# A change to a kernel

A Trainium2 kernel in raw Bass. Each change is traced through the code before it is run; then its result is given, and at the end why.

## The inputs

From the reference program:

~~~python
D_MODEL = 2048
BATCH = 1
SEQ = 256
DEPTH = 1
GRID_W = 64
MIX_WIDTH = D_MODEL
NA_WIDTH = D_MODEL // 4
NA_HEAD_DIM = 64
NA_HEADS = NA_WIDTH // NA_HEAD_DIM
NA_WIN_ROWS = 8
NA_WIN_COLS = 16
RW_WIDTH = 3 * D_MODEL // 8
RW_HEAD_DIM = 64
RW_HEADS = RW_WIDTH // RW_HEAD_DIM
DECAY_LORA = 64
ICLR_LORA = 64
GATE_LORA = 128
RET_WIDTH = MIX_WIDTH - NA_WIDTH - RW_WIDTH
RET_HEAD_DIM = 128
RET_HEADS = RET_WIDTH // RET_HEAD_DIM
RET_CHUNK = 128
NA_IN_COLS = 3 * NA_WIDTH
RW_IN_COLS = 3 * RW_WIDTH + 2 * DECAY_LORA + 2 * ICLR_LORA + GATE_LORA
RET_IN_COLS = 4 * RET_WIDTH
IN_COLS = NA_IN_COLS + RW_IN_COLS + RET_IN_COLS
D_FF = 4 * D_MODEL
NORM_EPS = 1e-6
LNX_EPS = 64e-5
kernel_name = 'hybrid_natten_rwkv7_retention_encoder'
_drawn_inputs = setup_inputs
def setup_inputs(seed: int = 0) -> dict:
    key = jax.random.key(seed)
    ks = jax.random.split(key, 24)
    f32 = jnp.float32
    def nrm(k, shape, scale):
        return jax.random.normal(k, shape, f32) * scale
    def gain(k, shape, base=1.0):
        return base + 0.05 * jax.random.normal(k, shape, f32)
    return {
        'x': nrm(ks[0], (BATCH, SEQ, D_MODEL), 1.0),
        'pre_mix_g': gain(ks[1], (DEPTH, D_MODEL)),
        'w_in': nrm(ks[2], (DEPTH, D_MODEL, IN_COLS), D_MODEL ** -0.5),
        'na_rpb': nrm(ks[3], (DEPTH, NA_HEADS, 2 * NA_WIN_ROWS - 1, 2 * NA_WIN_COLS - 1), 0.5),
        'rw_mu_prev': jax.random.uniform(ks[4], (DEPTH, RW_IN_COLS), f32, 0.0, 0.5),
        'rw_mu_next': jax.random.uniform(ks[5], (DEPTH, RW_IN_COLS), f32, 0.0, 0.5),
        'rw_w0': jax.random.uniform(ks[6], (DEPTH, 2, RW_WIDTH), f32, -4.0, 1.0),
        'rw_w2': nrm(ks[7], (DEPTH, 2, DECAY_LORA, RW_WIDTH), 0.5 * DECAY_LORA ** -0.5),
        'rw_a0': nrm(ks[8], (DEPTH, 2, RW_WIDTH), 0.5),
        'rw_a2': nrm(ks[9], (DEPTH, 2, ICLR_LORA, RW_WIDTH), 0.5 * ICLR_LORA ** -0.5),
        'rw_k_k': gain(ks[10], (DEPTH, RW_WIDTH), 0.85),
        'rw_k_a': gain(ks[11], (DEPTH, RW_WIDTH), 1.0),
        'rw_r_k': nrm(ks[12], (DEPTH, RW_HEADS, RW_HEAD_DIM), 0.1),
        'rw_g2': nrm(ks[13], (DEPTH, GATE_LORA, RW_WIDTH), GATE_LORA ** -0.5),
        'rw_lnx_g': gain(ks[14], (DEPTH, RW_WIDTH)),
        'rw_lnx_b': nrm(ks[15], (DEPTH, RW_WIDTH), 0.02),
        'w_out': nrm(ks[16], (DEPTH, MIX_WIDTH, D_MODEL), MIX_WIDTH ** -0.5),
        'post_mix_g': gain(ks[17], (DEPTH, D_MODEL)),
        'pre_mlp_g': gain(ks[18], (DEPTH, D_MODEL)),
        'w_up': nrm(ks[19], (DEPTH, D_MODEL, D_FF), D_MODEL ** -0.5),
        'w_down': nrm(ks[20], (DEPTH, D_FF, D_MODEL), D_FF ** -0.5),
        'post_mlp_g': gain(ks[21], (DEPTH, D_MODEL)),
    }
def setup_inputs(seed=0):
    import zlib
    import numpy as np
    out = dict(_drawn_inputs(seed))
    spreads = {}
    factors = {'rw_w2': 2.84, 'rw_k_k': 4.04, 'rw_lnx_b': 5.356}
    for name, (base, spread) in spreads.items():
        noise = np.random.default_rng([zlib.crc32(name.encode()), seed]).standard_normal(out[name].shape)
        drawn = base * np.exp(spread * noise) if base else spread * noise
        out[name] = __import__('jax').numpy.asarray(drawn.astype(out[name].dtype))
    for name, factor in factors.items():
        out[name] = (out[name] * factor).astype(out[name].dtype)
    return out
~~~

## The kernel

This version passes the check below. Parts that the changes do not touch are left out, as marked.

~~~python
from contextlib import ExitStack
import math
import numpy as np
import concourse.bass as bass
from concourse import mybir
ALU = mybir.AluOpType
ACT = mybir.ActivationFunctionType
F32 = mybir.dt.float32
F32R = mybir.dt.float32r
AX_X = mybir.AxisListType.X
ds = bass.ds
P = 128
T = 256
# ... lines 14 to 16 left out
NA_W, RW_W, RET_W = D // 4, 3 * D // 8, 3 * D // 8
NA_HEADS, NA_HD = NA_W // 64, 64
GRID_W, ROWS, WIN = 64, T // 64, 16
NA_T, RW_CT, RET_CT = 3 * NA_W // P, RW_W // P, RET_W // P
# ... lines 21 to 25 left out
C = 64
NC = T // C
LEVELS = [2, 4, 8, 16, 32]
EPS, LNX_EPS = 1e-6, 64e-5
DECAY = math.exp(-0.5)
UNIT = 2048
RAW = 4
# ... lines 33 to 54 left out
    half = np.arange(P) // C
    put("ones", (half[:, None] == half[None]).astype(np.float32))
    turn = np.zeros((P, P), np.float32)
# ... lines 58 to 76 left out
    off = np.stack([(j // (2 * m) == t // (2 * m)) & (j // m != t // m) for m in [1] + LEVELS], 1)
# ... lines 78 to 94 left out
def layer(nc, x, pre_mix_g, w_in, na_rpb, rw_mu_prev, rw_mu_next, rw_w0, rw_w2, rw_a0, rw_a2, rw_k_k, rw_k_a,
          rw_r_k, rw_g2, rw_lnx_g, rw_lnx_b, w_out, post_mix_g, pre_mlp_g, w_up, w_down, post_mlp_g,
          cst_d, decay_d, out):
    with ExitStack() as ctx:
        def sb(name, shape, dt=F32):
            return ctx.enter_context(nc.sbuf_tensor(name, shape, dt))
        def sem(name):
            return ctx.enter_context(nc.semaphore(name))
        raw = sb("raw", [P, RAW, UNIT])
# ... lines 104 to 111 left out
        small = sb("small", [P, 256])
        ARENA = 24640
        arena = sb("arena", [P, ARENA])
        psum = ctx.enter_context(nc.psum_tensor("psum", [P, 8, 512], F32))
        bank = [psum[:, b] for b in range(8)]
# ... lines 117 to 119 left out
        def vect(name):
            return vec[:, VEC[name][0]:VEC[name][1]]
        ident, ones, turn = const("ident"), const("ones"), const("turn")
        bm_mask = const("bm").rearrange("p (d e t) -> p d e t", d=2, e=2)
        lower = const("lower").rearrange("p (d j) -> p d j", d=2)
        off = const("off").rearrange("p (m t) -> p m t", t=C)
        eye = const("eye")
        keep = const("keep")
        def cut(at, *shape):
            n = int(np.prod(shape))
            assert at + n <= ARENA, (at, n)
            v = arena[:, at:at + n]
            names = "abcd"[:len(shape)]
            if len(shape) == 1:
                return v
            return v.rearrange(f"p ({' '.join(names)}) -> p {' '.join(names)}",
                               **{k: s for k, s in zip(names[1:], shape[1:])})
        zs = cut(0, RW_T, T)
        zr, zk, zv = zs[:, 0:RW_CT], zs[:, RW_CT:2 * RW_CT], zs[:, 2 * RW_CT:3 * RW_CT]
        z_wd, z_ad, z_gd = (zs[:, 3 * RW_CT + n] for n in range(3))
        a0_ = RW_T * T
        sig_w = cut(a0_, 2, RW_CT, T)
        rate = cut(a0_ + 3072, 2, RW_CT, T)
        kkn = cut(a0_ + 6144, RW_CT, T)
        L = a0_ + 7680
# ... lines 145 to 151 left out
        kk_sq = cut(L + 4 * RW_W, RW_CT, T)
        cs = cut(L, T)
        ce = cut(L + 256, T)
        e_inc = cut(L + 512, T)
        e_exc = cut(L + 768, T)
        e_inv = cut(L + 1024, T)
        kd = cut(L + 1280, 2, T)
# ... lines 159 to 177 stand in the diff
        y_rw = cut(a0_ + 6144, RW_CT, T)
        znr = cut(0, NA_T + RET_T, T)
# ... lines 180 to 182 left out
        bias = cut(L, NA_HEADS, TT, T)
# ... lines 184 to 204 left out
        s = {n: sem(n) for n in (
            "x_in", "consts_in", "vec_in", "lora_in", "g2_in", "bias_in", "flip_in", "decay_in", "gain_in", "x_again", "out_written",
            "ss_done", "ms_done", "sq_done", "rs_done", "xn_ready", "xt_done", "h_hi", "h_lo",
            "vec_t", "vec_ready", "coef_ready",
# ... lines 209 to 215 stand in the diff
            "bias_ready", "vna_done", "vna_ready", "k_copied", "q_ready", "sc_done", "mx_ready", "p_ready", "rinv_ready",
            "pt_done", "pt_ready", "o_done", "yq_ready", "yqt_done", "y_na_hi", "y_na_lo",
# ... lines 218 to 224 left out
        def stream(eng, first, count, convert, drain=None):
# ... lines 226 to 243 left out
        def raw_landed(eng, c, i):
            eng.wait_ge(raw_in[c % RAW], 16 * (i + c // RAW + 1))
        def link(eng, counter, name, ins):
            counter[0] += 1
            ins.then_inc(s[name], 1)
            eng.wait_ge(s[name], counter[0])
        def stand(eng, name, value, passed):
            eng.wait_ge(s[name], value)
# ... lines 252 to 257 stand in the diff
        @block.sync
        def _(sp):
            sp.dma_start(x_in, x[0].rearrange("(t p) d -> p t d", p=P)).then_inc(s["x_in"], 16)
            sp.dma_start(cst[:], cst_d).then_inc(s["consts_in"], 16)
            for name, v in (("g1", pre_mix_g), ("g2", pre_mlp_g), ("mup", rw_mu_prev), ("mun", rw_mu_next),
# ... lines 263 to 266 left out
                sp.dma_start(vstage[a:b, :], v.rearrange("l (t p) -> (l t) p", p=P)).then_inc(s["vec_in"], 16)
# ... lines 268 to 278 left out
            def columns(view, tile):
                return view[:, :, ds(tile * P, P)]
            def rows(view, tile):
                return view[:, ds(tile, 1), :].rearrange("p k c -> p (k c)")
            for n in range(RAW):
                fetch(n, 0, columns(w_in_v, NA_T + n), wait=False)
            with sp.Fori(0, (RW_T - 5) // 4) as i:
# ... lines 286 to 291 stand in the diff
            sp.wait_ge(s["y_rw_ready"], 1)
            for i in range(ROWS):
                half = GRID_W * (i % 2)
                for r in range(ROWS):
# ... lines 296 to 298 left out
                    sp.dma_start(dst, src).then_inc(s["bias_in"], 16)
            sp.dma_start(flip, decay_d[:, RET_CT * 3 * P:]).then_inc(s["flip_in"], 16)
# ... lines 301 to 324 left out
        def _(pool):
            step = [0]
            def nxt(ins):
                link(pool, step, "pool_step", ins)
# ... lines 329 to 331 left out
            pool.dma_start(w2s, rw_w2.rearrange("l d r c -> (l d r) c")).then_inc(s["lora_in"], 16)
# ... lines 333 to 361 stand in the diff
            win = const("win").unsqueeze(1).broadcast_to([P, TT * ROWS, GRID_W])
            for h in range(NA_HEADS):
                b_h = bias[:, h].rearrange("p t (r c) -> p (t r) c", c=GRID_W)
                pool.tensor_tensor(b_h, b_h, win, ALU.add).then_inc(s["bias_ready"], 1)
            pool.wait_ge(s["bank_free"], RW_PAIRS + NR_PAIRS)
            with pool.Fori(0, NA_T // 3) as i:
                stand(pool, "sc_done", i, "pool_passed")
                pool.tensor_copy(k_s, tile_of(znr, i + NA_T // 3)).then_inc(s["k_copied"], 1)
# ... lines 370 to 387 left out
        def _(dve):
            step = [0]
# ... lines 390 to 406 left out
            dve.tensor_scalar(small[:, 32:32 + RW_CT], vect("ka"), -1.0, 1.0, ALU.mult, ALU.add)
# ... lines 408 to 437 left out
            nxt(dve.reciprocal(kk_ss, kk_ss))
# ... lines 439 to 467 stand in the diff
                    dve.scalar_tensor_tensor(k_[:, :, 0:C], chunks(bn), -1.0, chunks(e_inv), ALU.mult, ALU.mult)
# ... lines 469 to 555 stand in the diff
            mean, rstd = small[:, 96:96 + N], small[:, 128:128 + N]
            wide = [P, N, C]
            nxt(dve.tensor_reduce(mean, y, AX_X, ALU.add))
            nxt(dve.tensor_scalar(mean, mean, -1.0 / C, None, ALU.mult))
            nxt(dve.tensor_tensor(y, y, mean.unsqueeze(2).broadcast_to(wide), ALU.add))
            nxt(dve.tensor_tensor(ysq, y, y, ALU.mult))
            nxt(dve.tensor_reduce(rstd, ysq, AX_X, ALU.add))
            dve.tensor_scalar(rstd, rstd, 1.0 / C, LNX_EPS, ALU.mult, ALU.add).then_inc(s["ln_ms"], 1)
# ... lines 564 to 578 left out
            base = step[0]
# ... lines 580 to 584 left out
                dve.tensor_reduce(top.rearrange("p (e t) -> p e t", e=2), scores, AX_X, ALU.max).then_inc(s["dve_step"], 1)
# ... lines 586 to 674 left out
        def _(act):
# ... lines 676 to 683 left out
            def split_h(gain):
                for k in range(KT):
                    act.wait_ge(s["xt_done"], gain[1] + k + 1)
                    act.activation(act_hi[:, k], bank[2 + k % 6][:, 0:T], ACT.Copy,
                                   scale=vect(gain[0])[:, k:k + 1]).then_inc(s["h_hi"], 1)
# ... lines 689 to 714 left out
            for n, (dst, bias_name) in enumerate(((sig_w, "w0"), (rate, "a0"))):
                for d in range(2):
                    for t in range(RW_CT):
# ... lines 718 to 720 left out
                        last = act.activation(dst[:, d, t], bank[2 + f % 6][:, (t % 2) * T:(t % 2 + 1) * T], ACT.Sigmoid,
                                              bias=vect(bias_name)[:, d * RW_CT + t:d * RW_CT + t + 1])
                        if t % 2:
                            last.then_inc(s["lora_free"], 1)
            act.wait_ge(s["lora_free"], 2 * RW_CT)
            act.sem_inc(s["gates_ready"], 2)
            for n in range(3):
                act.wait_ge(s["kk_summed"], n + 1)
# ... lines 729 to 772 stand in the diff
            for n in range(3):
                act.wait_ge(s["gate_done"], n + 1)
                act.activation(gate[:, 2 * n:2 * n + 2].rearrange("p a t -> p (a t)"), bank[2 + n], ACT.Copy).then_inc(
                    s["gate_ready"], 1)
            act.wait_ge(s["y_rw_ready"], 1)
            def to_znr(k, i):
                act.wait_ge(s["gemm_done"], 4 * i + (RW_T + 2 * k + 2))
                act.activation(znr[:, ds(4 * i + 2 * k, 2), :].rearrange("p a t -> p (a t)"), bank[(k + RW_PAIRS) % 2],
                               ACT.Copy).then_inc(s["bank_free"], 1)
# ... lines 782 to 853 left out
        def _(pe):
# ... lines 855 to 905 left out
            for n in range(3):
                pe.wait_ge(s["lora_free"], 7 + n)
                pe.matmul(bank[2 + n], ones, kk_sq[:, 2 * n:2 * n + 2].rearrange("p a t -> p (a t)"), start=True,
# ... lines 909 to 1006 stand in the diff
                    last = pe.matmul(bank[2 + n][:, (t % 2) * T:(t % 2 + 1) * T], g2s[:, t * P:(t + 1) * P], z_gd,
# ... lines 1008 to 1010 left out
            for t in range(RW_CT):
                for c in range(NC):
                    for e in range(2):
                        h, o = slice(e * C, e * C + C), slice((1 - e) * C, (2 - e) * C)
                        at = (t % 2) * T + c * C
# ... lines 1016 to 1132 left out
def kernel(**inputs):
# ... lines 1134 to 1139 left out
    args = [nc.dram_tensor(n, a.shape, mybir.dt.from_np(a.dtype), kind="ExternalInput").ap() for n, a in arrays.items()]
    args.append(nc.dram_tensor("out_x", (1, T, D), F32, kind="ExternalOutput").ap())
# ... lines 1142 to 1144 left out
~~~

## The check

Each version is built for the chip and then run in the instruction-level simulator with its race detector on. The run must end, and the outputs must be finite and agree with the reference within bounds. A version can fail by a data race, a semaphore race, a deadlock, NaN or inf, wrong values, a read of memory that it has not written, or a refusal by the build. The simulator fills memory that was never written with NaN and refuses most reads of bytes that still belong to an earlier tile. The race detector takes semaphore waits and drains, with what follows from them, as order. Queue order serves between TensorE's matmuls and transposes, except in the row-tile case below; on another engine it does not order a compute instruction's write after an earlier compute instruction's read, whatever the distance. It also counts as data races, when nothing orders them, two engines on one PSUM bank and 32-partition quadrant, reads included; two matmuls from different row tiles of one tiling mode into one bank and quadrant; and two Pool instructions in which different Q7 cores both read or both write the same 16 partitions, the cores being counted from each operand's start partition. A wait on an engine's compute instruction covers its earlier compute instructions. Most reads of SBUF or PSUM bytes last written under another tensor's name are refused, padding included.

## Change 1, to the kernel above

~~~diff
--- before.py
+++ after.py
@@ -159,19 +159,21 @@
         bn = cut(L + 1792, T)
         tmp = cut(L + 2048, T)
         zd = cut(L, 2 * NC, 2, C)
-        xbd = cut(L + 1024, 2 * NC, P)
-        p1s = cut(L + 2048, 2 * NC, C)
-        ar = cut(L + 2560, 2, NC, 3 * C)
-        bk = cut(L + 4096, 2, NC, 3 * C)
-        bms = cut(L + 5632, 4 * NC, P)
-        abd = cut(L + 7680, 2 * NC, P)
-        bkt = cut(L + 8704, 2, 2 * NC, C)
-        uv = cut(L + 9728, 2 * NC, 2, C)
-        gs = cut(L + 10752, 2, C)
-        state = cut(L + 10880, 2, C)
-        state_dec = cut(L + 11008, 2, C)
-        vst = cut(L + 11136, T)
-        ec = small[:, 16:24].rearrange("p (d c) -> p d c", d=2)
+        zt = cut(L + 1024, 2 * NC, C)
+        p1s = cut(L + 1536, 2 * NC, C)
+        bk = cut(L + 2304, 2, NC, 3 * C)
+        gs = cut(L + 3840, 2, C)
+        state = cut(L + 3968, 2, C)
+        state_dec = cut(L + 4096, 2, C)
+        vst = cut(L + 4224, T)
+        ar, bms, abd, bkt, uv, ec = [], [], [], [], [], []
+        for q, (mem, at) in enumerate(((arena, L + 4480), (raw[:].rearrange("p r n -> p (r n)"), 0))):
+            ar.append(mem[:, at:at + 1536].rearrange("p (d c n) -> p d c n", d=2, c=NC))
+            bms.append(mem[:, at + 1536:at + 3584].rearrange("p (n t) -> p n t", t=P))
+            abd.append(mem[:, at + 3584:at + 4608].rearrange("p (n t) -> p n t", t=P))
+            bkt.append(mem[:, at + 4608:at + 5632].rearrange("p (e n k) -> p e n k", e=2, k=C))
+            uv.append(mem[:, at + 5632:at + 6656].rearrange("p (n e v) -> p n e v", e=2, v=C))
+            ec.append(small[:, 16 + 8 * q:24 + 8 * q].rearrange("p (d c) -> p d c", d=2))
         gate = cut(a0_, RW_CT, T)
         g2s = cut(a0_ + 3072, RW_W)
         ysq = cut(L, RW_CT * NC, C)
@@ -209,7 +211,7 @@
             "hi_done", "lo_done", "gemm_done", "bank_free", "pad_free", "zs_ready",
             "gates_ready", "lora_done", "lora_free", "kk_raw", "kk_sqd", "kk_summed", "kk_root", "kk_ready",
             "cum_ready", "exp_ready", "kb_ready", "bonus_in", "kd_scaled", "kd_summed", "pool_passed", "act_passed", "v_copied", "tilde_ready", "bm_done", "a_done",
-            "bkt_done", "vb_done", "bm_ready", "a_ready", "bkt_ready", "vb_ready", "zd_ready", "t_done", "x_ready", "x_clear",
+            "bkt_done", "vb_done", "bm_ready", "a_ready", "bkt_ready", "vb_ready", "zd_ready", "t_done", "zt_ready", "p0_ready", "pe_passed",
             "p1_done", "v_part", "p1_ready", "q_done", "z_ready", "gy_done", "g_low", "g_high", "u_done", "u_low", "u_high",
             "s_done", "s_ready", "dec_ready", "y_done", "y_copied", "y_added", "rw_cleared",
             "ln_ms", "ln_root", "ln_ready", "gate_done", "gate_ready", "yt_done", "y_rw_ready",
@@ -252,6 +254,23 @@
             eng.sem_inc(s[passed], 1)
         def tile_of(view, i):
             return view[:, ds(i, 1), :].rearrange("p a t -> p (a t)")
+        def rw_tiles(eng, prepare, level, chunk):
+            def turn(t, p, first=False, last=False):
+                if not last:
+                    prepare(t, p)
+                for n in range(len(LEVELS)):
+                    pieces = chunk(t - 1, 1 - p, n) if not first and n < NC else None
+                    if not last:
+                        level(t, p, n, pieces)
+                    elif pieces:
+                        for piece in pieces:
+                            piece()
+            turn(0, 0, first=True)
+            with eng.Fori(0, (RW_CT - 2) // 2) as i:
+                turn(2 * i + 1, 1)
+                turn(2 * i + 2, 0)
+            turn(RW_CT - 1, 1)
+            turn(RW_CT, 0, last=True)
         def chunks(view):
             return view.rearrange("p (c t) -> p c t", t=C)
         RW_PAIRS, NR_PAIRS, UP_PAIRS = (RW_T + 1) // 2, (NA_T + RET_T) // 2, FF_T // 2
@@ -286,6 +305,7 @@
                 for k in range(4):
                     fetch(4 + k, i, columns(w_in_v, i * 4 + (NA_T + 4 + k)))
             fetch(RW_T - 1, 0, columns(w_in_v, NA_T + RW_T - 1))
+            sp.wait_ge(s["y_added"], 2 * RW_CT)
             with sp.Fori(0, NA_T // 4) as i:
                 for k in range(4):
                     fetch(RW_T + k, i, columns(w_in_v, i * 4 + k))
@@ -333,29 +353,32 @@
             pool.dma_start(a2s, rw_a2.rearrange("l d r c -> (l d r) c")).then_inc(s["lora_in"], 16)
             pool.wait_ge(s["lora_free"], 2 * RW_CT)
             pool.wait_ge(s["kk_ready"], 1)
-            pool.memset(abd, 0.0).then_inc(s["rw_cleared"], 1)
-            with pool.Fori(0, RW_CT) as i:
-                k_i = tile_of(zk, i)
-                for d in range(2):
-                    stand(pool, "kd_scaled", i * 2 + d + 1, "pool_passed")
+            for q in range(2):
+                pool.memset(abd[q], 0.0).then_inc(s["rw_cleared"], 1)
+            def prepare(t, p):
+                k_i = tile_of(zk, t)
+                for d in range(2):
+                    stand(pool, "kd_scaled", 2 * t + (d + 1), "pool_passed")
                     pool.tensor_tensor(kd[:, d], kd[:, d], k_i, ALU.mult).then_inc(s["pool_step"], 1)
                     if d == 1:
-                        stand(pool, "tilde_ready", i * 2 + 1, "pool_passed")
-                    rate_i = rate[:, d, ds(i, 1), :].rearrange("p a t -> p (a t)")
-                    pool.tensor_tensor(bn, tile_of(kkn, i), rate_i, ALU.mult).then_inc(s["kb_ready"], 1)
-                pool.wait_ge(s["pool_step"], i * 2 + 2)
+                        stand(pool, "tilde_ready", 2 * t + 1, "pool_passed")
+                    pool.tensor_tensor(bn, tile_of(kkn, t), tile_of(rate[:, d], t), ALU.mult).then_inc(s["kb_ready"], 1)
+                pool.wait_ge(s["pool_step"], 2 * t + 2)
                 pool.tensor_tensor(tmp, kd[:, 0], kd[:, 1], ALU.add).then_inc(s["kd_summed"], 1)
-                stand(pool, "vb_done", i, "pool_passed")
-                pool.tensor_copy(vst, tile_of(zv, i)).then_inc(s["v_copied"], 1)
-                stand(pool, "kd_summed", i + 1, "pool_passed")
-                stand(pool, "tilde_ready", i * 2 + 2, "pool_passed")
-                pool.memset(xbd, 0.0).then_inc(s["x_clear"], 1)
-                for n in (1, 2):
-                    stand(pool, "s_ready", i * 3 + n, "pool_passed")
+                stand(pool, "vb_done", t, "pool_passed")
+                pool.tensor_copy(vst, tile_of(zv, t)).then_inc(s["v_copied"], 1)
+            def level(t, p, n, pieces):
+                for piece in pieces or ():
+                    piece()
+            def chunk(b, q, n):
+                def decay_state():
+                    stand(pool, "s_ready", 3 * b + n, "pool_passed")
                     for d in range(2):
                         c = n if d == 0 else NC - 1 - n
-                        last = pool.tensor_scalar(state_dec[:, d], state[:, d], ec[:, d, c:c + 1], None, ALU.mult)
+                        last = pool.tensor_scalar(state_dec[:, d], state[:, d], ec[q][:, d, c:c + 1], None, ALU.mult)
                     last.then_inc(s["dec_ready"], 1)
+                return [decay_state] if n in (1, 2) else []
+            rw_tiles(pool, prepare, level, chunk)
             pool.wait_ge(s["ln_ms"], 1)
             pool.dma_start(g2s, rw_g2[0]).then_inc(s["g2_in"], 16)
             pool.wait_ge(s["bias_in"], 16 * ROWS * ROWS)
@@ -439,29 +462,27 @@
             dve.tensor_tensor(kkn, kkn, kk_ss, ALU.mult).then_inc(s["kk_ready"], 1)
             dve.wait_ge(s["kk_ready"], 1)
             dve.wait_ge(s["lora_free"], 2 * RW_CT)
-            dve.wait_ge(s["rw_cleared"], 1)
-            base = step[0]
-            with dve.Fori(0, RW_CT) as i:
-                kk_i, r_i, v_i = tile_of(kkn, i), tile_of(zr, i), tile_of(zv, i)
-                y_i = chunks(tile_of(zk, i))
-                for d in range(2):
-                    s_i = sig_w[:, d, ds(i, 1), :].rearrange("p a t -> p (a t)")
+            dve.wait_ge(s["rw_cleared"], 2)
+            def prepare(t, p):
+                kk_i, r_i, v_i = tile_of(kkn, t), tile_of(zr, t), tile_of(zv, t)
+                for d in range(2):
+                    s_i = tile_of(sig_w[:, d], t)
                     if d == 1:
-                        dve.wait_ge(s["exp_ready"], 6 * i + 3)
+                        dve.wait_ge(s["exp_ready"], 6 * t + 3)
                     dve.tensor_tensor_scan(cs, keep, s_i, 0.0, ALU.mult, ALU.add).then_inc(s["cum_ready"], 1)
-                    dve.wait_ge(s["cum_ready"], 5 * i + 2 * d + 1)
+                    dve.wait_ge(s["cum_ready"], 5 * t + (2 * d + 1))
                     if d == 0:
                         dve.tensor_tensor(ce, cs, s_i, ALU.subtract).then_inc(s["cum_ready"], 1)
                     else:
                         dve.tensor_tensor(chunks(ce), chunks(cs)[:, :, C - 1:C].broadcast_to([P, NC, C]), chunks(cs),
                                           ALU.subtract).then_inc(s["cum_ready"], 1)
-                        dve.wait_ge(s["cum_ready"], 5 * i + 4)
+                        dve.wait_ge(s["cum_ready"], 5 * t + 4)
                         dve.tensor_tensor(cs, ce, s_i, ALU.add).then_inc(s["cum_ready"], 1)
-                    dve.wait_ge(s["exp_ready"], 6 * i + 3 * d + 3)
-                    dve.wait_ge(s["kb_ready"], 2 * i + d + 1)
+                    dve.wait_ge(s["exp_ready"], 6 * t + (3 * d + 3))
+                    dve.wait_ge(s["kb_ready"], 2 * t + (d + 1))
                     last_t = C - 1 if d == 0 else 0
-                    dve.tensor_copy(ec[:, d], chunks(e_inc)[:, :, last_t])
-                    a_, k_ = ar[:, d], bk[:, d]
+                    dve.tensor_copy(ec[p][:, d], chunks(e_inc)[:, :, last_t])
+                    a_, k_ = ar[p][:, d], bk[:, d]
                     dve.tensor_tensor(a_[:, :, 0:C], chunks(kk_i), chunks(e_exc), ALU.mult)
                     dve.tensor_tensor(a_[:, :, C:2 * C], chunks(r_i), chunks(e_inc), ALU.mult)
                     dve.tensor_tensor(a_[C:P, :, 2 * C:3 * C], chunks(kk_i)[C:P], chunks(e_exc)[C:P], ALU.mult)
@@ -469,87 +490,105 @@
                     dve.tensor_tensor(k_[:, :, C:2 * C], chunks(kd[:, d]), chunks(e_inv), ALU.mult)
                     dve.scalar_tensor_tensor(k_[C:P, :, 2 * C:3 * C], chunks(bn)[C:P], -1.0, chunks(e_inv)[C:P],
                                              ALU.mult, ALU.mult).then_inc(s["tilde_ready"], 1)
-                dve.wait_ge(s["kd_summed"], i + 1)
-                dve.scalar_tensor_tensor(tmp, tmp, vect("rk")[:, ds(i, 1)], r_i, ALU.mult, ALU.mult).then_inc(
+                dve.wait_ge(s["kd_summed"], t + 1)
+                dve.scalar_tensor_tensor(tmp, tmp, vect("rk")[:, ds(t, 1)], r_i, ALU.mult, ALU.mult).then_inc(
                     s["bonus_in"], 1)
-                dve.wait_ge(s["vb_done"], i + 1)
-                uv_d = uv.rearrange("p (d c) e v -> p d c e v", d=2)
-                v_ps = bank[5][:, 0:T].rearrange("p (c v) -> p c v", v=C)
-                for d in range(2):
-                    dve.tensor_copy(uv_d[C:P, d, :, 0, :], v_ps[C:P])
-                    dve.tensor_copy(uv_d[0:C, d, :, 1, :], v_ps[0:C]).then_inc(s["vb_ready"], 1)
-                dve.tensor_tensor(r_i, bank[5][:, T:2 * T], v_i, ALU.mult).then_inc(s["vb_ready"], 1)
-                for d in range(2):
-                    dve.wait_ge(s["bm_done"], 2 * i + d + 1)
+                for d in range(2):
+                    dve.wait_ge(s["bm_done"], 2 * t + (d + 1))
                     for e in range(2):
-                        dve.tensor_tensor(bms[:, (2 * d + e) * NC:(2 * d + e + 1) * NC],
-                                          bank[2 * d + e].rearrange("p (c t) -> p c t", t=P),
+                        dve.tensor_tensor(bms[p][:, (2 * d + e) * NC:(2 * d + e + 1) * NC],
+                                          bank[4 + 2 * d + e].rearrange("p (c t) -> p c t", t=P),
                                           bm_mask[:, d, e].unsqueeze(1).broadcast_to([P, NC, P]),
                                           ALU.mult).then_inc(s["bm_ready"], 1)
-                dve.wait_ge(s["a_done"], i + 1)
-                a_ps = bank[4].rearrange("p (d c j) -> p d c j", d=2, c=NC)
+                dve.wait_ge(s["a_done"], t + 1)
+                a_ps = bank[2].rearrange("p (d c j) -> p d c j", d=2, c=NC)
                 for e in range(2):
                     h = slice(e * C, e * C + C)
                     for d in range(2):
-                        last = dve.tensor_tensor(abd[h, d * NC:(d + 1) * NC, h], a_ps[h, d],
+                        last = dve.tensor_tensor(abd[p][h, d * NC:(d + 1) * NC, h], a_ps[h, d],
                                                  lower[h, d].unsqueeze(1).broadcast_to([C, NC, C]), ALU.mult)
                 last.then_inc(s["a_ready"], 1)
-                dve.wait_ge(s["bm_ready"], 4 * i + 4)
-                for e in range(2):
-                    h = slice(e * C, e * C + C)
-                    for d in range(2):
+                dve.wait_ge(s["bm_ready"], 4 * t + 4)
+                for d in range(2):
+                    for e in range(2):
+                        h = slice(e * C, e * C + C)
                         last = dve.tensor_tensor(p1s[h, d * NC:(d + 1) * NC],
-                                                 bms[h, (2 * d + e) * NC:(2 * d + e + 1) * NC, h],
+                                                 bms[p][h, (2 * d + e) * NC:(2 * d + e + 1) * NC, h],
                                                  off[h, 0].unsqueeze(1).broadcast_to([C, NC, C]), ALU.mult)
-                last.then_inc(s["dve_step"], 1)
-                dve.wait_ge(s["dve_step"], i + (base + 1))
-                twice = [P, 2 * NC, 2, C]
-                dve.tensor_tensor(zd, p1s.unsqueeze(2).broadcast_to(twice),
-                                  eye.unsqueeze(1).unsqueeze(1).broadcast_to(twice), ALU.add).then_inc(s["zd_ready"], 1)
-                q_ps = bank[5].rearrange("p (n t) -> p n t", t=C)
-                for n in range(len(LEVELS)):
-                    dve.wait_ge(s["p1_done"], 5 * i + n + 1)
-                    dve.tensor_tensor(p1s, bank[4].rearrange("p (n t) -> p n t", t=C),
-                                      off[:, n + 1].unsqueeze(1).broadcast_to([P, 2 * NC, C]),
+                    last.then_inc(s["p0_ready"], 1)
+                for d in range(2):
+                    dve.wait_ge(s["p0_ready"], 2 * t + (d + 1))
+                    dve.tensor_tensor(zd[:, d * NC:(d + 1) * NC], p1s[:, d * NC:(d + 1) * NC].unsqueeze(2).broadcast_to(
+                        twice), eye.unsqueeze(1).unsqueeze(1).broadcast_to(twice), ALU.add).then_inc(s["zd_ready"], 1)
+                dve.wait_ge(s["vb_done"], t + 1)
+                uv_d = uv[p].rearrange("p (d c) e v -> p d c e v", d=2)
+                v_ps = bank[2][:, 0:T].rearrange("p (c v) -> p c v", v=C)
+                for d in range(2):
+                    dve.tensor_copy(uv_d[C:P, d, :, 0, :], v_ps[C:P])
+                    dve.tensor_copy(uv_d[0:C, d, :, 1, :], v_ps[0:C]).then_inc(s["vb_ready"], 1)
+                dve.tensor_tensor(r_i, bank[2][:, T:2 * T], v_i, ALU.mult).then_inc(s["vb_ready"], 1)
+            twice = [P, NC, 2, C]
+            def level(t, p, n, pieces):
+                for d in range(2):
+                    half = slice(d * NC, (d + 1) * NC)
+                    if pieces:
+                        pieces[d]()
+                    dve.wait_ge(s["p1_done"], 10 * t + (2 * n + d + 1))
+                    dve.tensor_tensor(p1s[:, half], bank[4 + d][:, 0:T].rearrange("p (n t) -> p n t", t=C),
+                                      off[:, n + 1].unsqueeze(1).broadcast_to([P, NC, C]),
                                       ALU.mult).then_inc(s["p1_ready"], 1)
-                    dve.wait_ge(s["q_done"], 5 * i + n + 1)
+                if pieces:
+                    pieces[2]()
+                for d in range(2):
+                    half = slice(d * NC, (d + 1) * NC)
+                    q_ps = bank[4 + d][:, T:2 * T].rearrange("p (n t) -> p n t", t=C)
+                    dve.wait_ge(s["q_done"], 10 * t + (2 * n + d + 1))
                     if n < len(LEVELS) - 1:
-                        dve.tensor_tensor(zd, q_ps.unsqueeze(2).broadcast_to(twice), zd, ALU.add).then_inc(
-                            s["zd_ready"], 1)
+                        dve.tensor_tensor(zd[:, half], q_ps.unsqueeze(2).broadcast_to(twice), zd[:, half],
+                                          ALU.add).then_inc(s["zd_ready"], 1)
                     else:
                         for e in range(2):
                             h = slice(e * C, e * C + C)
-                            last = dve.tensor_tensor(abd[h, :, h], q_ps[h], zd[h, :, 0], ALU.add)
+                            last = dve.tensor_tensor(abd[p][h, half, h], q_ps[h], zd[h, half, 0], ALU.add)
                         last.then_inc(s["z_ready"], 1)
-                for n in range(NC):
-                    gy = [bank[n % 2 + 4 * e][:, 0:2 * C].rearrange("p (d v) -> p d v", d=2) for e in range(2)]
-                    both = slice(n, 2 * NC - n, 2 * NC - 1 - 2 * n)
-                    dve.wait_ge(s["gy_done"], 4 * i + n + 1)
+                if pieces:
+                    pieces[3]()
+            def chunk(b, q, n):
+                gy = [bank[e][:, 0:2 * C].rearrange("p (d v) -> p d v", d=2) for e in range(2)]
+                both = slice(n, 2 * NC - n, 2 * NC - 1 - 2 * n)
+                def g():
+                    dve.wait_ge(s["gy_done"], 4 * b + (n + 1))
                     dve.tensor_copy(gs[C:P], gy[1][C:P]).then_inc(s["g_high"], 1)
-                    dve.wait_ge(s["u_done"], 4 * i + n + 1)
-                    dve.tensor_copy(uv[C:P, both, 1], bank[2][C:P, 0:2 * C].rearrange("p (d v) -> p d v", d=2)).then_inc(
+                def u():
+                    dve.wait_ge(s["u_done"], 4 * b + (n + 1))
+                    dve.tensor_copy(uv[q][C:P, both, 1], bank[3][C:P, 0:2 * C].rearrange("p (d v) -> p d v", d=2)).then_inc(
                         s["u_high"], 1)
-                    if n < NC - 1:
-                        dve.wait_ge(s["s_done"], 3 * i + n + 1)
-                        if n:
-                            dve.wait_ge(s["dec_ready"], 2 * i + n)
-                        for d in range(2):
-                            c = n if d == 0 else NC - 1 - n
-                            new = bank[3][:, d * C:(d + 1) * C]
-                            if n == 0:
-                                last = dve.tensor_scalar(state[:, d], new, ec[:, d, c:c + 1], None, ALU.mult)
-                            else:
-                                last = dve.scalar_tensor_tensor(state[:, d], new, ec[:, d, c:c + 1], state_dec[:, d],
-                                                                ALU.mult, ALU.add)
-                        last.then_inc(s["s_ready"], 1)
-                    if n >= 2:
-                        dve.wait_ge(s["y_done"], 4 * i + n + 1)
-                        dve.wait_ge(s["y_copied"], 2 * i + 2)
-                        order = slice(NC - 1 - n, n + 1, 2 * n - NC + 1)
-                        dve.tensor_tensor(y_i[0:C, order], gy[1][0:C], y_i[0:C, order], ALU.add)
-                        dve.tensor_tensor(y_i[C:P, order], gy[0][C:P], y_i[C:P, order], ALU.add).then_inc(
-                            s["y_added"], 1)
-            step[0] = base + RW_CT
+                def new_state():
+                    if n == NC - 1:
+                        return
+                    dve.wait_ge(s["s_done"], 3 * b + (n + 1))
+                    if n:
+                        dve.wait_ge(s["dec_ready"], 2 * b + n)
+                    for d in range(2):
+                        c = n if d == 0 else NC - 1 - n
+                        new = bank[3][:, d * C:(d + 1) * C]
+                        if n == 0:
+                            last = dve.tensor_scalar(state[:, d], new, ec[q][:, d, c:c + 1], None, ALU.mult)
+                        else:
+                            last = dve.scalar_tensor_tensor(state[:, d], new, ec[q][:, d, c:c + 1], state_dec[:, d],
+                                                            ALU.mult, ALU.add)
+                    last.then_inc(s["s_ready"], 1)
+                def add_y():
+                    if n < 2:
+                        return
+                    dve.wait_ge(s["y_done"], 4 * b + (n + 1))
+                    dve.wait_ge(s["y_copied"], 2 * b + 2)
+                    y_i = chunks(tile_of(zk, b))
+                    order = slice(NC - 1 - n, n + 1, 2 * n - NC + 1)
+                    dve.tensor_tensor(y_i[0:C, order], gy[1][0:C], y_i[0:C, order], ALU.add)
+                    dve.tensor_tensor(y_i[C:P, order], gy[0][C:P], y_i[C:P, order], ALU.add).then_inc(s["y_added"], 1)
+                return g, u, new_state, add_y
+            rw_tiles(dve, prepare, level, chunk)
             dve.wait_ge(s["y_added"], 2 * RW_CT)
             y = zk.rearrange("p i (c v) -> p (i c) v", v=C)
             N = RW_CT * NC
@@ -729,44 +768,54 @@
                 act.activation(kk_ss[:, 2 * n:2 * n + 2].rearrange("p a t -> p (a t)"), bank[2 + n], ACT.Sqrt).then_inc(
                     s["kk_root"], 1)
             act.wait_ge(s["kk_ready"], 1)
-            with act.Fori(0, RW_CT) as i:
-                stand(act, "z_ready", i, "act_passed")
-                for d in range(2):
-                    act.activation(kd[:, d], rate[:, d, ds(i, 1), :].rearrange("p a t -> p (a t)"), ACT.Identity,
-                                   bias=small[:, ds(i + 32, 1)], scale=vect("ka")[:, ds(i, 1)]).then_inc(
-                        s["kd_scaled"], 1)
-                for d in range(2):
-                    act.wait_ge(s["cum_ready"], 5 * i + 3 * d + 2)
+            def prepare(t, p):
+                stand(act, "z_ready", 2 * t, "act_passed")
+                for d in range(2):
+                    act.activation(kd[:, d], tile_of(rate[:, d], t), ACT.Identity, bias=small[:, ds(t + 32, 1)],
+                                   scale=vect("ka")[:, ds(t, 1)]).then_inc(s["kd_scaled"], 1)
+                for d in range(2):
+                    act.wait_ge(s["cum_ready"], 5 * t + (3 * d + 2))
                     if d == 1:
-                        act.wait_ge(s["tilde_ready"], 2 * i + 1)
+                        act.wait_ge(s["tilde_ready"], 2 * t + 1)
                     act.activation(e_inc, cs, ACT.Exp, scale=-DECAY).then_inc(s["exp_ready"], 1)
                     act.activation(e_exc, ce, ACT.Exp, scale=-DECAY).then_inc(s["exp_ready"], 1)
                     act.activation(e_inv, cs, ACT.Exp, scale=DECAY).then_inc(s["exp_ready"], 1)
-                act.wait_ge(s["bkt_done"], i + 1)
+                act.wait_ge(s["bkt_done"], t + 1)
                 for e in range(2):
-                    act.activation(bkt[:, e], bank[6 + e].rearrange("p (n k) -> p n k", k=C), ACT.Copy).then_inc(
+                    act.activation(bkt[p][:, e], bank[4 + e].rearrange("p (n k) -> p n k", k=C), ACT.Copy).then_inc(
                         s["bkt_ready"], 1)
-                act.wait_ge(s["x_clear"], i + 1)
-                t_ps = psum[:, 6:8].rearrange("p b (n t) -> p (b n) t", t=P)
-                for n in range(len(LEVELS)):
-                    act.wait_ge(s["t_done"], 5 * i + n + 1)
+            def level(t, p, n, pieces):
+                for d in range(2):
+                    if pieces:
+                        pieces[d]()
+                    t_ps = bank[6 + d].rearrange("p (n t) -> p n t", t=P)
+                    act.wait_ge(s["t_done"], 10 * t + (2 * n + d + 1))
                     for e in range(2):
                         h = slice(e * C, e * C + C)
-                        act.activation(xbd[h, :, h], t_ps[h, :, h], ACT.Copy).then_inc(s["x_ready"], 1)
-                for n in range(NC):
-                    gy = [bank[n % 2 + 4 * e][:, 0:2 * C].rearrange("p (d v) -> p d v", d=2) for e in range(2)]
-                    both = slice(n, 2 * NC - n, 2 * NC - 1 - 2 * n)
-                    act.wait_ge(s["gy_done"], 4 * i + n + 1)
+                        last = act.activation(zt[h, d * NC:(d + 1) * NC], t_ps[h, :, h], ACT.Copy)
+                    last.then_inc(s["zt_ready"], 1)
+                if pieces:
+                    pieces[2]()
+            def chunk(b, q, n):
+                gy = [bank[e][:, 0:2 * C].rearrange("p (d v) -> p d v", d=2) for e in range(2)]
+                both = slice(n, 2 * NC - n, 2 * NC - 1 - 2 * n)
+                def g():
+                    act.wait_ge(s["gy_done"], 4 * b + (n + 1))
                     act.activation(gs[0:C], gy[0][0:C], ACT.Copy).then_inc(s["g_low"], 1)
-                    act.wait_ge(s["u_done"], 4 * i + n + 1)
-                    act.activation(uv[0:C, both, 0], bank[2][0:C, 0:2 * C].rearrange("p (d v) -> p d v", d=2),
+                def u():
+                    act.wait_ge(s["u_done"], 4 * b + (n + 1))
+                    act.activation(uv[q][0:C, both, 0], bank[3][0:C, 0:2 * C].rearrange("p (d v) -> p d v", d=2),
                                    ACT.Copy).then_inc(s["u_low"], 1)
-                    if n < 2:
-                        act.wait_ge(s["y_done"], 4 * i + n + 1)
-                        y_i = chunks(tile_of(zk, i))
-                        order = slice(n, NC - n, NC - 1 - 2 * n)
-                        act.activation(y_i[0:C, order], gy[1][0:C], ACT.Copy)
-                        act.activation(y_i[C:P, order], gy[0][C:P], ACT.Copy).then_inc(s["y_copied"], 1)
+                def y():
+                    if n >= 2:
+                        return
+                    act.wait_ge(s["y_done"], 4 * b + (n + 1))
+                    y_i = chunks(tile_of(zk, b))
+                    order = slice(n, NC - n, NC - 1 - 2 * n)
+                    act.activation(y_i[0:C, order], gy[1][0:C], ACT.Copy)
+                    act.activation(y_i[C:P, order], gy[0][C:P], ACT.Copy).then_inc(s["y_copied"], 1)
+                return g, u, y
+            rw_tiles(act, prepare, level, chunk)
             act.wait_ge(s["ln_ms"], 1)
             rstd = small[:, 128:128 + RW_CT * NC]
             act.activation(rstd, rstd, ACT.Sqrt).then_inc(s["ln_root"], 1)
@@ -909,98 +958,122 @@
                           stop=True).then_inc(s["kk_summed"], 1)
             pe.wait_ge(s["kk_root"], 3)
             pe.wait_ge(s["bank_free"], RW_PAIRS)
-            with pe.Fori(0, RW_CT) as i:
-                for d in range(2):
-                    pe.wait_ge(s["tilde_ready"], 2 * i + d + 1)
+            def prepare(t, p):
+                for d in range(2):
+                    pe.wait_ge(s["tilde_ready"], 2 * t + (d + 1))
                     for e in range(2):
                         h = slice(e * C, e * C + C)
                         for c in range(NC):
-                            last = pe.matmul(bank[2 * d + e][:, c * P:(c + 1) * P], bk[h, d, c, e * C:e * C + P],
-                                             ar[h, d, c, e * C:e * C + P], start=True, stop=True)
+                            last = pe.matmul(bank[4 + 2 * d + e][:, c * P:(c + 1) * P], bk[h, d, c, e * C:e * C + P],
+                                             ar[p][h, d, c, e * C:e * C + P], start=True, stop=True)
                     last.then_inc(s["bm_done"], 1)
+                pe.wait_ge(s["vb_ready"], 3 * t)
+                for d in range(2):
+                    for c in range(NC):
+                        for e in range(2):
+                            h = slice(e * C, e * C + C)
+                            last = pe.matmul(bank[2][h, (d * NC + c) * C:(d * NC + c + 1) * C], ar[p][h, d, c, 0:C],
+                                             bk[h, d, c, 0:C], start=True, stop=True)
+                last.then_inc(s["a_done"], 1)
+                pe.wait_ge(s["bm_ready"], 4 * t + 2)
+                for d in range(2):
                     for e in range(2):
                         h = slice(e * C, e * C + C)
                         for c in range(NC):
-                            last = pe.transpose(bank[6 + e][:, (d * NC + c) * C:(d * NC + c + 1) * C],
+                            last = pe.transpose(bank[4 + e][:, (d * NC + c) * C:(d * NC + c + 1) * C],
                                                 bk[h, d, c, e * C:e * C + P], ident[h, h])
                 last.then_inc(s["bkt_done"], 1)
-                for d in range(2):
-                    for c in range(NC):
-                        for e in range(2):
-                            h = slice(e * C, e * C + C)
-                            last = pe.matmul(bank[4][h, (d * NC + c) * C:(d * NC + c + 1) * C], ar[h, d, c, 0:C],
-                                             bk[h, d, c, 0:C], start=True, stop=True)
-                last.then_inc(s["a_done"], 1)
-                pe.wait_ge(s["v_copied"], i + 1)
-                pe.wait_ge(s["bonus_in"], i + 1)
-                pe.matmul(bank[5][:, T:2 * T], ones, tmp, start=True, stop=True)
+                pe.wait_ge(s["v_copied"], t + 1)
+                pe.wait_ge(s["bonus_in"], t + 1)
+                pe.wait_ge(s["a_ready"], t + 1)
+                pe.matmul(bank[2][:, T:2 * T], ones, tmp, start=True, stop=True)
                 for c in range(NC):
                     for e in range(2):
                         h, o = slice(e * C, e * C + C), slice((1 - e) * C, (2 - e) * C)
-                        last = pe.matmul(bank[5][o, c * C:(c + 1) * C], vst[h, c * C:(c + 1) * C], ident[h, h],
+                        last = pe.matmul(bank[2][o, c * C:(c + 1) * C], vst[h, c * C:(c + 1) * C], ident[h, h],
                                          start=True, stop=True)
                 last.then_inc(s["vb_done"], 1)
-                pe.wait_ge(s["a_ready"], i + 1)
-                for n in range(len(LEVELS)):
-                    pe.wait_ge(s["zd_ready"], 5 * i + n + 1)
-                    for m in range(2 * NC):
-                        last = pe.matmul(bank[4][:, m * C:(m + 1) * C], abd[:, m], zd[:, m, 0], start=True, stop=True)
+                pe.wait_ge(s["bkt_ready"], 2 * t + 2)
+                pe.wait_ge(s["bm_ready"], 4 * t + 4)
+            def level(t, p, n, pieces):
+                for d in range(2):
+                    if pieces:
+                        pieces[d]()
+                    pe.wait_ge(s["zd_ready"], 10 * t + (2 * n + d + 1))
+                    for m in range(NC):
+                        last = pe.transpose(bank[6 + d][:, m * P:(m + 1) * P],
+                                            zd[:, d * NC + m].rearrange("p a t -> p (a t)"), ident)
+                    last.then_inc(s["t_done"], 1)
+                    for m in range(NC):
+                        for e in range(2):
+                            h = slice(e * C, e * C + C)
+                            last = pe.matmul(bank[4 + d][h, m * C:(m + 1) * C], abd[p][h, d * NC + m, h],
+                                             zd[h, d * NC + m, 0], start=True, stop=True)
                     last.then_inc(s["p1_done"], 1)
+                if pieces:
+                    pieces[2]()
+                for d in range(2):
+                    stand(pe, "p1_ready", 10 * t + (2 * n + d + 1), "pe_passed")
+                    stand(pe, "zt_ready", 10 * t + (2 * n + d + 1), "pe_passed")
+                    for m in range(NC):
+                        for e in range(2):
+                            h = slice(e * C, e * C + C)
+                            last = pe.matmul(bank[4 + d][h, T + m * C:T + (m + 1) * C], zt[h, d * NC + m],
+                                             p1s[h, d * NC + m], start=True, stop=True)
+                    last.then_inc(s["q_done"], 1)
+            def chunk(b, q, n):
+                gy = [bank[e][:, 0:2 * C].rearrange("p (d v) -> p d v", d=2) for e in range(2)]
+                cd = (n, NC - 1 - n)
+                at = (0, 1) if n < 2 else (1, 0)
+                def g():
+                    if n in (0, 3):
+                        pe.wait_ge(s["y_added"], 2 * b + n // 3)
+                    else:
+                        pe.wait_ge(s["y_copied"], 2 * b + n)
                     if n == 0:
-                        pe.wait_ge(s["bkt_ready"], 2 * i + 2)
-                    for m in range(2 * NC):
-                        last = pe.transpose(bank[6 + m // NC][:, (m % NC) * P:(m % NC + 1) * P],
-                                            zd[:, m].rearrange("p a t -> p (a t)"), ident)
-                    last.then_inc(s["t_done"], 1)
-                    pe.wait_ge(s["p1_ready"], 5 * i + n + 1)
-                    pe.wait_ge(s["x_ready"], 10 * i + 2 * n + 2)
-                    for m in range(2 * NC):
-                        last = pe.matmul(bank[5][:, m * C:(m + 1) * C], xbd[:, m], p1s[:, m], start=True, stop=True)
-                    last.then_inc(s["q_done"], 1)
-                pe.wait_ge(s["z_ready"], i + 1)
-                for n in range(NC):
-                    gy = [bank[n % 2 + 4 * e][:, 0:2 * C].rearrange("p (d v) -> p d v", d=2) for e in range(2)]
-                    if n == 2:
-                        pe.wait_ge(s["y_copied"], 2 * i + 1)
-                    if n == 3:
-                        pe.wait_ge(s["y_copied"], 2 * i + 2)
-                    cd = (n, NC - 1 - n)
-                    at = (0, 1) if n < 2 else (1, 0)
+                        pe.wait_ge(s["z_ready"], 2 * b + 2)
                     for d in range(2):
                         for e in range(2):
                             o = slice((1 - e) * C, (2 - e) * C)
-                            last = pe.matmul(gy[e][:, at[d]], bms[o, (2 * d + e) * NC + cd[d]], uv[o, d * NC + cd[d], e],
-                                             start=d == 0, stop=n == 0, skip_group_check=True)
+                            last = pe.matmul(gy[e][:, at[d]], bms[q][o, (2 * d + e) * NC + cd[d]],
+                                             uv[q][o, d * NC + cd[d], e], start=d == 0, stop=n == 0,
+                                             skip_group_check=True)
                     if n:
                         last.then_inc(s["v_part"], 1)
-                        pe.wait_ge(s["v_part"], 3 * i + n)
-                        pe.wait_ge(s["s_ready"], 3 * i + n)
+                        pe.wait_ge(s["v_part"], 3 * b + n)
+                        pe.wait_ge(s["s_ready"], 3 * b + n)
                         for d in range(2):
                             for e in range(2):
                                 h = slice(e * C, e * C + C)
-                                last = pe.matmul(gy[e][:, at[d]], ar[h, d, cd[d], e * C:e * C + P], state[h, d],
+                                last = pe.matmul(gy[e][:, at[d]], ar[q][h, d, cd[d], e * C:e * C + P], state[h, d],
                                                  start=False, stop=True, skip_group_check=True)
                     last.then_inc(s["gy_done"], 1)
-                    pe.wait_ge(s["g_low"], 4 * i + n + 1)
-                    pe.wait_ge(s["g_high"], 4 * i + n + 1)
+                def u():
+                    pe.wait_ge(s["g_low"], 4 * b + (n + 1))
+                    pe.wait_ge(s["g_high"], 4 * b + (n + 1))
                     for d in range(2):
-                        last = pe.matmul(bank[2][:, d * C:(d + 1) * C], abd[:, d * NC + cd[d]], gs[:, at[d]], start=True,
-                                         stop=True)
+                        last = pe.matmul(bank[3][:, d * C:(d + 1) * C], abd[q][:, d * NC + cd[d]], gs[:, at[d]],
+                                         start=True, stop=True)
                     last.then_inc(s["u_done"], 1)
-                    pe.wait_ge(s["u_low"], 4 * i + n + 1)
-                    pe.wait_ge(s["u_high"], 4 * i + n + 1)
+                def state_and_y():
+                    pe.wait_ge(s["u_low"], 4 * b + (n + 1))
+                    pe.wait_ge(s["u_high"], 4 * b + (n + 1))
                     if n < NC - 1:
                         for d in range(2):
                             for e in range(2):
-                                last = pe.matmul(bank[3][e * C:(e + 1) * C, d * C:(d + 1) * C], bkt[:, e, d * NC + cd[d]],
-                                                 uv[:, d * NC + cd[d], e], start=True, stop=True)
+                                last = pe.matmul(bank[3][e * C:(e + 1) * C, d * C:(d + 1) * C],
+                                                 bkt[q][:, e, d * NC + cd[d]], uv[q][:, d * NC + cd[d], e],
+                                                 start=True, stop=True)
                         last.then_inc(s["s_done"], 1)
                     for d in range(2):
                         for e in range(2):
                             h = slice(e * C, e * C + C)
-                            last = pe.matmul(gy[e][:, at[d]], bms[h, (2 * d + e) * NC + cd[d]], uv[h, d * NC + cd[d], e],
-                                             start=False, stop=True, skip_group_check=True)
+                            last = pe.matmul(gy[e][:, at[d]], bms[q][h, (2 * d + e) * NC + cd[d]],
+                                             uv[q][h, d * NC + cd[d], e], start=False, stop=True,
+                                             skip_group_check=True)
                     last.then_inc(s["y_done"], 1)
+                return g, u, state_and_y
+            rw_tiles(pe, prepare, level, chunk)
             pe.wait_ge(s["g2_in"], 16)
             for n in range(3):
                 for t in range(2 * n, 2 * n + 2):
~~~

### Trace

**Step 1. Hunks in order.**
- Layout: `xbd` goes, `zt` enters at L+1024 and `p1s` moves to L+1536. `bk`, `gs`, `state`, `state_dec` and `vst` move. `ar, bms, abd, bkt, uv` get two copies, one at arena L+4480 and one in `raw`; `ec` gets two copies in `small`.
- Semaphores: `x_ready` and `x_clear` go; `zt_ready`, `p0_ready` and `pe_passed` enter.
- `rw_tiles`: turn t runs prepare(t), then level(t, n) for n=0..4 woven with chunk(t-1, n) for n=0..3.
- sync: waits `y_added` 12 before the NA fetches.
- Pool: clears both `abd`; prepare, and decay at n=1,2.
- DVE: prepare, levels per direction d, chunk pieces. Banks 2, 4..7 serve prepare and levels; banks 0, 1, 3 serve chunks.
- ACT: `kd`, exps, `bkt`, `zt`, chunk copies.
- PE: the same split; K=64 matmuls replace the K=128 ones in the levels.

**Step 2. Space.** RW_T = 21, so a0_ = 5376 and L = 13056. The arena copy ends at 13056+4480+6656 = 24192, at most 24640, so 448 columns (1792 bytes) remain. In `raw`, 6656 of 8192 columns are used. `bk` takes 1536 from 2304 and ends at 3840, where `gs` starts; `vst` ends at 4480. `ec` takes `small` 16..32, below the `ka` columns at 32. Any other users of 24..32 would stand in lines left out of the print. The sum fits.

**Step 3. `raw` against the fetches.** The RW fetches are 0..3, 4..19 and 20. Their readers must finish before `kk_ready`, since all of z comes from them. The NA fetches wait `y_added` 12. That increment follows `y_done` of tile 5, PE's last read of copy 1. The reuse is ordered.

**Step 4. Double-copy reuse.** DVE's prepare(2) rewrites `ar[0]`, `bms[0]`, `abd[0]`. Chunk(0) ran in turn 1, and DVE waited there for `y_done` 4 in `add_y` at n=3; PE's reads are covered. `ec[0]` is read by Pool at n=2, and DVE waited `dec_ready` 2b+2. ACT writes `bkt[0]` after `bkt_done` 3, issued by PE behind its old chunk work and a `tilde_ready` wait. These are ordered.

**Step 5. Banks 0, 1, 3.** g at n=1 waits `y_copied` 2b+1, n=2 waits 2b+2, n=3 waits `y_added` 2b+1, and the next tile's n=0 waits 2b+2. The row-tile switch in `gy[e]` therefore has a consumer's wait in between, and `v_part` separates the V part from the state part. Bank 3 holds u and then the new state: PE waits `u_low` and `u_high` before the state matmuls. The next u follows g's `s_ready` wait. No collision here.

**Step 6. Bank 2.** A waits `vb_ready` 3t; V and the bonus wait `a_ready` t+1. Each change of row tile in one quadrant has a DVE read between, waited for.

**Step 7. Banks 4..7.** The transposes into 4 and 5 wait `bm_ready` 4t+2, exactly d=0's two reads. The levels wait `bkt_ready` 2t+2 and `bm_ready` 4t+4. q into bank 4+d waits `p1_ready` and `zt_ready`. p1 of the next level waits `zd_ready`, incremented by the DVE instruction that read q. Counts: `zd_ready` 2+8 = 10 per tile, `p1_done`, `q_done`, `t_done` and `zt_ready` 10, `z_ready` 2. All match the wait values. ACT reads bank 6+d while DVE reads bank 4+d, which are different banks.

**Step 8. Level math.** The transpose of `zd` (two copies of Z side by side) puts half e's transpose at `t_ps[h, :, h]`. `zt` is then the stationary operand for Z·p1 in each half. `abd[p][h, .., h]` is the same diagonal block that K=128 used, so no values change.

**Step 9. Shared temporaries between tiles.** `zd` spans L..L+1024, over `cs`, `ce`, `e_inc`, `e_exc`. `zt` and `p1s` lie over `e_inv`, `kd`, `bn`. ACT's `kd` write stands on `z_ready` 2t, so PE's q reads of `zt` and `p1s` are finished. What does DVE have before its first write, `dve.tensor_tensor_scan(cs, keep, s_i, ...)`?

**Step 10. The DVE sequence from tile 1 to tile 2, inside the loop body (i=0).**
- Level n=4, d=0: waits `q_done` 19, reads `zd[h, 0:4, 0]` into `abd[1]`, increments `z_ready` to 3.
- d=1: waits `q_done` 20, reads `zd[h, 4:8, 0]`, increments `z_ready` to 4.
- `pieces` is None, because n=4 is not below NC.
- prepare(2), d=0: no wait, since the `exp_ready` wait stands under `if d == 1`. The scan writes `cs`, columns L..L+256.

`zd` slot m starts at L+128m, so the d=0 reads of slots 0 and 1 take L..L+64 and L+128..L+192, inside `cs`. This is a DVE write after a DVE read of the same bytes.

**Step 11. Can an indirect wait order it?** `q_done` 20 comes from PE after `p1_ready` 20 and `zt_ready` 20. Both stem from work before the final `zd` reads, and PE does not wait for `z_ready` there. PE waits `z_ready` only in g at n=0 of chunk(1), in turn 2 after prepare(2). ACT stands on `z_ready` 4, but DVE first waits for ACT through `exp_ready`, after the scan and the `ce` write. The removed code had PE's `z_ready` wait and then DVE's `gy_done` waits between the last level and the next scan; those now come later. The following write, `ce`, waits `cum_ready` for the scan, which covers earlier instructions. The scan itself has nothing. The Trainium skill's VectorE page says the drain between operations is no visibility fence. The check does not accept queue order on VectorE for a compute instruction's write after an earlier compute instruction's read.

**Step 12. Remaining places.** Pool waits `kd_scaled` before `bn`. `gs` rewrites follow `u_done`, and `state` rewrites follow `dec_ready` and `s_done`. DVE's `p1s` write over `bn` and `kd` follows `bm_done`, which follows `tilde_ready`. No cycle of waits appears: chunk g at n=0 needs only the previous turn's results.

**Step 13. Weighing.** The one fault found is the unordered overwrite of `zd` by the `cs` scan at each new tile. It exists on every schedule, since no wait path joins the two. Values may well be right, but the detector should report it. The forecast is a data race on SBUF at the start of a later tile's prepare.

Verdict before the run: it fails with a data race (chance of passing: 14 in 100).

### Result

The version failed with a data race.

~~~text
RaceCondition: Single-core race (core 0)
WRITE(arena) without proper synchronization with prior op READ(arena) which is DVE instruction #151, but this WRITE is only synchronized with DVE instructions through #150.
Prior Instruction I-1006 : DVE TensorTensor wait:S[q_done]>=9 out=[dt.float32@arena_set+21120:[[24640, 64], [128, 4], [1, 64]]] in=[dt.float32@psum_set+2304:[[4096, 64], [1, 256]], dt.float32@arena_set+13056:[[24640, 64], [128, 4], [1, 64]]] op=AluOpType.add 
Current Instruction I-1016 : DVE TensorScalarPtr out=[dt.float32@arena_set+13056:[[24640, 128], [1, 256]]] in=[dt.float32@cst_set+1984:[[2304, 128], [1, 256]], 0, dt.float32@arena_set:R[DVE_tmp_1027][[24640, 128], [1, 256]]] op0=AluOpType.mult reverse0=False op1=AluOpType.add reverse1=False apply_transpose=False is_tensor_scalar_addr=False is_scalar_tensor_tensor=True is_tensor_tensor_scan=True negate_second_output=False  update:S[cum_ready]++1
~~~

## Trying a fix

Steps 10 and 11 found this. READ I-1006 waits `q_done` 9 and reads `zd` at 13056, which is L; WRITE I-1016 is the `cs` scan there, synchronized only through DVE #150, not #151. It shows first from tile 0 to tile 1. `z_ready` 2t must precede the scan.

~~~diff
--- before.py
+++ after.py
@@ -466,4 +466,5 @@
             def prepare(t, p):
                 kk_i, r_i, v_i = tile_of(kkn, t), tile_of(zr, t), tile_of(zv, t)
+                dve.wait_ge(s["z_ready"], 2 * t)
                 for d in range(2):
                     s_i = tile_of(sig_w[:, d], t)
~~~

`z_ready` rises twice per tile, so 2t covers both direction halves of every earlier final read before `cs` or `ce` overwrites `zd`; at t = 0 the wait is empty. All its increments precede the wait on DVE itself, so no deadlock arises, and later ones follow it. No space or count changes. The other reuses of temporaries, banks and double copies appear ordered; the remaining risk is a hidden fault at a left-out line or in the later phases. Chance of passing: 85 in 100.

The patched version passed the check.

The run confirms that waiting for `z_ready` 2t before the scan removes the reported race, and that no fault in the left-out lines stops the build or the simulation; the patched version was not run on a chip. The patch supplies the missing order with a real wait on VectorE's own completions; on a chip, the queue likely kept that order already. The weave stays. The printed lines show no other place to mend.

## Why change 1 failed

The check's rule decides: queue order off TensorE does not order a compute instruction's write after an earlier compute instruction's read, whatever the distance.

The earlier code ran a tile's chunks between its last level and the next scan. PE's `z_ready` wait and DVE's `gy_done` wait supplied the order.

On a chip, VectorE is strict FIFO, three DVE instructions stand between the reported read and the scan, and the Trainium skill's VectorE page measured only stale reads after writes. Likely only the checker objects (not run).

The trace in hindsight. The forecast was right. Steps 9 to 11 decided it. Step 10 follows tile 1 to tile 2, correctly; the message shows the same pair one tile earlier. Step 6 is false: "Each change of row tile in one quadrant has a DVE read between". The 128-row bonus matmul into bank 2 is followed directly by the 64-row V matmuls; the check counts only row tiles of one tiling mode, so no fault follows. The patched version's pass settles the doubts of steps 3, 4, 5, 7 and 12 for the simulator only. Step 2 left any other users of `small` 24..32 unseen. No second fault was named, and none showed.

To carry over. When a loop is software-pipelined and one phase's scratch overlays the next phase's, list each engine's last reads before the new first write and check that a wait, direct or through other engines, covers them. For this check that holds for compute instructions on one queue too, except between TensorE's matmuls and transposes. A wait that has moved behind the new write no longer counts.
